# A change to a kernel

A Trainium2 kernel in Tile. Each change is traced through the code before it is run; then its result is given, and at the end why.

## The inputs

From the reference program:

~~~python
D_MODEL = 1024
BATCH = 1
SEQ = 512
DEPTH = 2
N_A_LAYERS = DEPTH // 2
N_B_LAYERS = DEPTH - N_A_LAYERS
HEAD_DIM = 64
MIX_WIDTH = D_MODEL
MEM_HEADS = 4
MEM_WIDTH = MEM_HEADS * HEAD_DIM
MAIN_WIDTH = MIX_WIDTH - MEM_WIDTH
CHUNK = 128
A_GROUPS = 6
A_GROUP_DIM = MAIN_WIDTH // A_GROUPS
FOX_HEADS = MAIN_WIDTH // HEAD_DIM
Q_BLOCK = 128
N_MEM = 256
D_FF = -(-8 * D_MODEL // (3 * 256)) * 256
RMS_EPS = 1e-6
LN_EPS = 1e-5
FORGET_BIAS = 4.0
kernel_name = "yoco_gmlp_fox_memory_hybrid"
_drawn_inputs = setup_inputs
def setup_inputs(seed: int = 0) -> dict:
    key = jax.random.key(seed)
    ks = jax.random.split(key, 24)
    f32 = jnp.float32
    def dense(k, shape, fan_in):
        return jax.random.normal(k, shape, f32) * (fan_in ** -0.5)
    def gain(k, shape):
        return 1.0 + 0.05 * jax.random.normal(k, shape, f32)
    x = jax.random.normal(ks[0], (BATCH, SEQ, D_MODEL), f32)
    mem = jax.random.normal(ks[1], (BATCH, N_MEM, D_MODEL), f32)
    w_shared_kv = jnp.concatenate([
        dense(ks[19], (D_MODEL, 2 * MAIN_WIDTH), D_MODEL),
        0.1 * dense(ks[20], (D_MODEL, FOX_HEADS), D_MODEL)], axis=-1)
    return {
        'x': x,
        'mem': mem,
        'ln_mix_pre': gain(ks[2], (DEPTH, D_MODEL)),
        'ln_mix_post': gain(ks[3], (DEPTH, D_MODEL)),
        'ln_ffn_pre': gain(ks[4], (DEPTH, D_MODEL)),
        'ln_ffn_post': gain(ks[5], (DEPTH, D_MODEL)),
        'ln_mem': gain(ks[6], (DEPTH, D_MODEL)),
        'w_mem_kv': dense(ks[7], (DEPTH, D_MODEL, 2 * MEM_WIDTH), D_MODEL),
        'w_out': dense(ks[8], (DEPTH, MIX_WIDTH, D_MODEL), MIX_WIDTH),
        'w_ffn_gate': dense(ks[9], (DEPTH, D_MODEL, D_FF), D_MODEL),
        'w_ffn_up': dense(ks[10], (DEPTH, D_MODEL, D_FF), D_MODEL),
        'w_ffn_down': dense(ks[11], (DEPTH, D_FF, D_MODEL), D_FF),
        'w_in_a': dense(ks[12], (N_A_LAYERS, D_MODEL, 2 * MAIN_WIDTH + MEM_WIDTH), D_MODEL),
        'w_spatial': dense(ks[13], (N_A_LAYERS, A_GROUPS, CHUNK, CHUNK), CHUNK),
        'b_spatial': 1.0 + 0.05 * jax.random.normal(ks[14], (N_A_LAYERS, A_GROUPS, CHUNK), f32),
        'ln_v_g': gain(ks[15], (N_A_LAYERS, MAIN_WIDTH)),
        'ln_v_b': 0.02 * jax.random.normal(ks[16], (N_A_LAYERS, MAIN_WIDTH), f32),
        'ln_shared': gain(ks[17], (D_MODEL,)),
        'w_shared_kv': w_shared_kv,
        'b_forget': FORGET_BIAS + 0.1 * jax.random.normal(ks[18], (FOX_HEADS,), f32),
        'w_in_b': dense(ks[21], (N_B_LAYERS, D_MODEL, MAIN_WIDTH + MEM_WIDTH), D_MODEL),
    }
def setup_inputs(seed=0):
    import zlib
    import numpy as np
    out = dict(_drawn_inputs(seed))
    spreads = {}
    factors = {'ln_mem': 5.18,
     'ln_v_b': 5.969,
     'b_forget': 28.472,
     'b_spatial': 2.788,
     'ln_v_g': 4.021,
     'ln_shared': 8.0}
    for name, (base, spread) in spreads.items():
        noise = np.random.default_rng([zlib.crc32(name.encode()), seed]).standard_normal(out[name].shape)
        drawn = base * np.exp(spread * noise) if base else spread * noise
        out[name] = jnp.asarray(drawn.astype(out[name].dtype))
    for name, factor in factors.items():
        out[name] = (out[name] * factor).astype(out[name].dtype)
    return out
~~~

## The kernel

This version passes the check below.

~~~python
from contextlib import ExitStack
import concourse.bass as bass
import concourse.tile as tile
from concourse import mybir
from concourse._compat import with_exitstack
F32 = mybir.dt.float32
F32R = mybir.dt.float32r
AF = mybir.ActivationFunctionType
ALU = mybir.AluOpType
AX = mybir.AxisListType
PSUM = bass.MemoryType.PSUM
P = 128
T = 512
D = 1024
KT = 8
TB = T // P
NMEM = 256
MAIN = 768
NG = 6
HID = 22
HEADS = 12
MH = 4
RMS_EPS = 1e-6
LN_EPS = 1e-5
NEG = -1.0e30
G_MIX_PRE, G_MIX_POST, G_FFN_PRE, G_FFN_POST, G_MEM, G_SHARED = 0, 2, 4, 6, 8, 10
HALVES = ((0, 256), (256, 512))
FULL = (0, 512)
ORDER = (6, 7, 0, 1, 2, 3, 4, 5)
@with_exitstack
def hybrid(ctx: ExitStack, tc: tile.TileContext, i: dict, out: bass.AP):
    nc = tc.nc
    cp = ctx.enter_context(tc.tile_pool(name="const", bufs=1))
    ap = ctx.enter_context(tc.tile_pool(name="acts", bufs=32))
    yp = ctx.enter_context(tc.tile_pool(name="plain", bufs=12))
    tp = ctx.enter_context(tc.tile_pool(name="temps", bufs=4))
    wp = ctx.enter_context(tc.tile_pool(name="weights", bufs=4))
    sp = ctx.enter_context(tc.tile_pool(name="small", bufs=8))
    pp = ctx.enter_context(tc.tile_pool(name="psum", bufs=3, space=PSUM))
    n_of = {}
    last_load = [None]
    def name(s):
        n_of[s] = n_of.get(s, 0) + 1
        return f"{s}_{n_of[s]}"
    def act(s, dt=F32R, shape=(P, T)):
        return ap.tile(list(shape), dt, tag="a", name=name(s))
    def plain(s, shape=(P, T), dt=F32):
        return yp.tile(list(shape), dt, tag="y", name=name(s))
    def prob(s, shape=(P, T)):
        return tp.tile(list(shape), F32, tag="p", name=name(s), bufs=6)
    def temp(s, shape=(P, T), tag="t", bufs=4, dt=F32):
        return tp.tile(list(shape), dt, tag=tag, name=name(s), bufs=bufs)
    def small(s, n=4, dt=F32):
        return sp.tile([P, n], dt, tag=f"s{n}", name=name(s))
    def ps(tag, shape=(P, T), s="ps"):
        return pp.tile(list(shape), F32, tag=tag, name=name(s), bufs=2 if tag == "tr" else 3)
    V, A, PE, G = nc.vector, nc.scalar, nc.tensor, nc.gpsimd
    gains = cp.tile([P, 11 * 8 + 8], F32, name="gains")
    nc.scalar.dma_start(gains, i["gains"])
    def gain(block, k):
        c = block * KT + k
        return gains[:, c : c + 1]
    ident = cp.tile([P, P], F32, name="ident")
    tmp = temp("ones")
    V.memset(tmp, 1.0)
    G.affine_select(out=ident, in_=tmp[:, :P], pattern=[[1, P]], compare_op=ALU.is_equal,
                    fill=0.0, base=0, channel_multiplier=-1)
    tri = cp.tile([P, T], F32R, name="tri")
    G.affine_select(out=tri, in_=tmp, pattern=[[1, T]], compare_op=ALU.is_ge,
                    fill=0.0, base=0, channel_multiplier=-1)
    ident_r = cp.tile([P, P], F32R, name="ident_r")
    V.tensor_copy(ident_r, ident)
    neg_f = temp("neg_f")
    V.memset(neg_f, 0.0)
    G.affine_select(out=neg_f[:, :P], in_=neg_f[:, :P], pattern=[[-1, P]], compare_op=ALU.is_ge,
                    fill=NEG, base=0, channel_multiplier=1)
    neg = cp.tile([P, P], F32R, name="neg")
    V.tensor_copy(neg, neg_f[:, :P])
    avg = cp.tile([P, 1], F32, name="avg")
    V.memset(avg, 1.0 / D)
    mhalf = cp.tile([P, 4], F32, name="mhalf")
    V.memset(mhalf, -0.5)
    def prepared(src, shape, eng=None):
        kt, w = shape
        n = kt * w
        raw = wp.tile([P, 1024], F32, tag="raw", name=name("raw"), bufs=2)
        dst = raw[:, :n].rearrange("p (a b) -> p a b", a=src.shape[1]) if len(src.shape) == 3 else raw[:, :n]
        last_load[0] = nc.sync.dma_start(dst, src)
        return weight_parts(raw, shape, eng)
    def weight_parts(raw, shape, eng=None):
        kt, w = shape
        n = kt * w
        hi = wp.tile([P, 1024], F32R, tag="hi", name=name("whi"))
        lo = wp.tile([P, 1024], F32R, tag="lo", name=name("wlo"))
        A.copy(hi[:, :n], raw[:, :n])
        (eng or V).tensor_sub(lo[:, :n], raw[:, :n], hi[:, :n])
        return [(hi[:, d : d + w], lo[:, d : d + w]) for d in range(0, n, w)]
    def mm3(o, w, x, start, stop):
        PE.matmul(o, w[0], x[0], start=start, stop=False)
        PE.matmul(o, w[0], x[1], start=False, stop=False)
        PE.matmul(o, w[1], x[0], start=False, stop=stop)
    def group(ws, xs, cols, tags, nk=KT, order=None, what="ps"):
        c0, c1 = cols
        outs = [ps(t, (P, c1 - c0), s=what) for t in tags]
        order = order or range(nk)
        for n, k in enumerate(order):
            for w, o in zip(ws, outs):
                mm3(o, w[k], (xs[k][0][:, c0:c1], xs[k][1][:, c0:c1]), n == 0, n == nk - 1)
        return outs
    def later(src_dst):
        with tc.issue_after(last_load[0].ins):
            for dst, src in src_dst:
                nc.sync.dma_start(dst, src)
    def split(src, hi, lo):
        A.copy(hi, src)
        V.tensor_sub(lo, src, hi)
    def scaled_parts(src, g, hi, lo):
        A.activation(hi, src, AF.Copy, scale=g)
        V.scalar_tensor_tensor(out=lo, in0=src, scalar=g, in1=hi, op0=ALU.mult, op1=ALU.subtract)
    def mean_cols(acc, tbs, st):
        for tb in tbs:
            PE.matmul(st[:, tb : tb + 1], acc[:, tb * P : (tb + 1) * P], avg, start=True, stop=True)
    def broadcast(r4, tbs, o, c0):
        for tb in tbs:
            PE.matmul(o[:, tb * P - c0 : (tb + 1) * P - c0], r4[:, tb : tb + 1].to_broadcast([P, P]),
                      ident, start=True, stop=True)
    def rsqrt(dst, src, n):
        G.tensor_tensor(out=dst, in0=src, in1=mhalf[:, :n], op=ALU.pow)
    class Norm:
        def __init__(self, s, width=T):
            self.acc = tp.tile([P, width], F32, tag="acc", name=name(f"acc_{s}"), bufs=2)
            self.r4 = small("r4")
            self.seen = {}
        def add(self, src, cols, eng=None):
            c0, c1 = cols
            if cols not in self.seen:
                self.seen[cols] = True
                A.activation(self.acc[:, c0:c1], src, AF.Square)
            else:
                sq = temp("sq", (P, 256), "sq", 3)
                A.activation(sq[:, : c1 - c0], src, AF.Square)
                (eng or G).tensor_add(self.acc[:, c0:c1], self.acc[:, c0:c1], sq[:, : c1 - c0])
        def finish(self, cols, extra=None):
            c0, c1 = cols
            tbs = range(c0 // P, c1 // P)
            t0, t1 = c0 // P, c1 // P
            st = ps("tr", (P, 4), s="st")
            mean_cols(self.acc, tbs, st)
            v = small("var")
            if extra is not None:
                e2 = small("e2")
                V.tensor_mul(e2[:, t0:t1], extra[:, t0:t1], extra[:, t0:t1])
                V.tensor_mul(v[:, t0:t1], st[:, t0:t1], e2[:, t0:t1])
                V.tensor_scalar_add(v[:, t0:t1], v[:, t0:t1], RMS_EPS)
            else:
                V.tensor_scalar_add(v[:, t0:t1], st[:, t0:t1], RMS_EPS)
            rsqrt(self.r4[:, t0:t1], v[:, t0:t1], t1 - t0)
            if extra is not None:
                V.tensor_mul(self.r4[:, t0:t1], self.r4[:, t0:t1], extra[:, t0:t1])
        def spread(self, cols, dst=None):
            c0, c1 = cols
            rb = ps("tr", (P, c1 - c0), s="rb")
            broadcast(self.r4, range(c0 // P, c1 // P), rb, c0)
            if dst is None:
                return rb
            V.tensor_copy(dst[:, c0:c1], rb)
    h = cp.tile([P, KT, T], F32, name="h")
    rbc = cp.tile([P, T], F32, name="rbc")
    def normed_parts(block, k, cols, hi, lo):
        c0, c1 = cols
        scaled_parts(h[:, k, c0:c1], gain(block, k), hi[:, c0:c1], lo[:, c0:c1])
    def parts(s):
        return [(act(f"{s}hi"), act(f"{s}lo")) for _ in range(KT)]
    mem_kv = []
    rmem = cp.tile([P, NMEM], F32, name="rmem")
    r4m = cp.tile([P, 2], F32, name="r4m")
    def load_mem():
        tiles = [plain("mem", (P, 2, NMEM)) for _ in range(KT // 2)]
        later([(t, i["mem"][:, 2 * k2 : 2 * k2 + 2, :]) for k2, t in enumerate(tiles)])
        return [tiles[k // 2][:, k % 2, :] for k in range(KT)]
    def mem_stats(memt):
        nm = Norm("mem", NMEM)
        for k in range(KT):
            nm.add(memt[k], (0, NMEM))
        nm.finish((0, NMEM))
        nm.spread((0, NMEM), rmem)
        V.tensor_copy(r4m, nm.r4[:, :2])
    def mem_project(layer, memt):
        xs = []
        for k in range(KT):
            t = act("mparts", shape=(P, 2, NMEM))
            scaled_parts(memt[k], gain(G_MEM + layer, k), t[:, 0, :], t[:, 1, :])
            xs.append((t[:, 0, :], t[:, 1, :]))
        keys = []
        for m in range(2):
            w = prepared(i["w_mem_k"][layer, m], (KT, P))
            [o] = group([w], xs, (0, NMEM), ["mm"])
            kf = temp("memk", (P, NMEM))
            V.tensor_mul(kf, o, rmem)
            hi = cp.tile([P, NMEM], F32R, tag=f"memk_hi{m}", name=f"memk_hi{layer}{m}")
            lo = cp.tile([P, NMEM], F32R, tag=f"memk_lo{m}", name=f"memk_lo{layer}{m}")
            split(kf, hi, lo)
            keys.append((hi, lo))
        vals = []
        ws = [prepared(i["w_mem_v"][layer, kh], (4, 256)) for kh in range(2)]
        for mt in range(2):
            o = ps("mm", (P, 256), s="memv")
            for k in range(KT):
                w = ws[k // 4][k % 4]
                mm3(o, (xs[k][0][:, mt * P : (mt + 1) * P], xs[k][1][:, mt * P : (mt + 1) * P]),
                    w, k == 0, k == KT - 1)
            vf = temp("memv", (P, 256))
            V.tensor_scalar_mul(vf, o, r4m[:, mt : mt + 1])
            hi = cp.tile([P, 2, 192], F32R, tag=f"memv_hi{mt}", name=f"memv_hi{layer}{mt}")
            lo = cp.tile([P, 2, 192], F32R, tag=f"memv_lo{mt}", name=f"memv_lo{layer}{mt}")
            value_parts(vf.rearrange("p (a b) -> p a b", a=2), hi, lo)
            vals.append((hi, lo))
        return keys, vals
    def value_parts(src, hi, lo):
        G.memset(hi[:, :, 64:128].bitcast(F32), 0.0)
        G.memset(lo[:, :, 64:128].bitcast(F32), 0.0)
        for j in range(2):
            s = src[:, :, j * 64 : (j + 1) * 64]
            a, b = hi[:, :, j * 128 : j * 128 + 64], lo[:, :, j * 128 : j * 128 + 64]
            A.copy(a, s)
            V.tensor_sub(b, s, a)
    def store(src, mixed, m):
        mixed[m] = act("mixedhi"), act("mixedlo")
        split(src, *mixed[m])
    class Softmax:
        def __init__(self):
            self.nmx, self.sm = small("nmx"), small("sm")
            self.p, self.tr = {}, {}
        def weigh(self, tb, lg, p):
            c = slice(tb, tb + 1)
            V.reduce_max(out=self.nmx[:, c], in_=lg, axis=AX.X, negate=True)
            A.activation(p, lg, AF.Exp, bias=self.nmx[:, c], accum_out=self.sm[:, c])
            self.p[tb] = p
        def norm(self, tb):
            c, p = slice(tb, tb + 1), self.p[tb]
            V.reciprocal(self.sm[:, c], self.sm[:, c])
            V.tensor_scalar_mul(p, p, self.sm[:, c])
        def turn(self, n, pieces):
            tr = ps("tr", s="tr")
            hi, lo = temp("pT", dt=F32R), temp("pT", dt=F32R)
            for at, src in enumerate(pieces):
                PE.transpose(tr[:, at * P : (at + 1) * P], src, ident)
            w = len(pieces) * P
            split(tr[:, :w], hi[:, :w], lo[:, :w])
            self.tr[n] = hi, lo
    class MemHead(Softmax):
        def __init__(self, layer, pr, j, q, shared, dst):
            super().__init__()
            self.kv, self.pr, self.j, self.q, self.shared, self.dst = mem_kv[layer], pr, j, q[pr], shared, dst
            self.blocks = (0, 1)
        def logits(self, tb):
            if tb % 2:
                self.two = prob("mp", (P, 2, NMEM))
            lg = ps("lg", (P, NMEM), s="mlg")
            r, c = slice(64 * self.j, 64 * self.j + 64), slice(tb * P, (tb + 1) * P)
            q, k = self.q, self.kv[0][self.pr]
            mm3(lg, (q[0][r, c], q[1][r, c]), (k[0][r, :], k[1][r, :]), True, True)
            self.weigh(tb, lg, self.two[:, tb % 2, :])
        def transpose(self, b):
            self.turn(b, [self.p[tb][:, b * P : (b + 1) * P] for tb in range(TB)])
        def values(self, b):
            if self.j == 0 and b == 0:
                self.shared.append(ps("lg", s="mo"))
            v = self.kv[1][b]
            c = slice(64 * self.j, 64 * self.j + 128)
            mm3(self.shared[0], (v[0][:, self.pr, c], v[1][:, self.pr, c]), self.tr[b],
                (self.j, b) == (0, 0), (self.j, b) == (1, 1))
            if (self.j, b) == (1, 1):
                store(self.shared[0], self.dst, 6 + self.pr)
    class FoxHead(Softmax):
        TURNS = ((0,), (1, 3), (2,))
        def __init__(self, pr, j, shared, pad, cL, cR, dst):
            super().__init__()
            self.pr, self.j, self.shared, self.pad, self.cL, self.cR, self.dst = pr, j, shared, pad, cL, cR, dst
            self.blocks = (0, 1, 2)
        def logits(self, tb):
            q, kk = self.shared["qk"]
            n_h = 2 * self.pr + self.j
            r = slice(64 * self.j, 64 * self.j + 64)
            p0, t3 = 32 * (n_h % 4), n_h // 4
            n = (tb + 1) * P
            c = slice(tb * P, n)
            lg = ps("mm" if tb == 0 else "lg", s="lg")
            PE.matmul(lg[:, :n], q[0][r, c], kk[0][r, :n], start=True, stop=False)
            PE.matmul(lg[:, :n], q[0][r, c], kk[1][r, :n], start=False, stop=False)
            PE.matmul(lg[:, :n], q[1][r, c], kk[0][r, :n], start=False, stop=False)
            PE.matmul(lg[:, :n], self.cL[t3][p0 : p0 + 12, c], self.cR[p0 : p0 + 12, :n], start=False,
                      stop=False, tile_position=(p0, 0))
            PE.matmul(lg[:, c], ident_r, neg, start=False, stop=True)
            if tb:
                self.room = prob("p")
            if tb == 2:
                self.beside = self.room
            at = 384 if tb == 0 else 0
            self.weigh(tb, lg[:, :n], (self.beside if tb == 0 else self.room)[:, at : at + n])
        def transpose(self, b):
            self.turn(b, [self.p[tb][:, sb * P : (sb + 1) * P] for sb in self.TURNS[b] for tb in range(sb, TB)])
        def values(self, b):
            if self.j == 0 and b == 0:
                self.shared["o"] = ps("mm", s="o")
            o, at = self.shared["o"], 0
            c = slice(64 * self.j, 64 * self.j + 128)
            for sb in self.TURNS[b]:
                n = T - sb * P
                x = tuple(t[:, at : at + n] for t in self.tr[b])
                mm3(o[:, sb * P :], (self.pad[0][:, sb, c], self.pad[1][:, sb, c]), x,
                    (self.j, sb) == (0, 0), (self.j, sb) == (1, 2))
                at += n
            if (self.j, b) == (1, 2):
                store(o, self.dst, self.pr)
    def attend(heads, before={}):
        prev = None
        for n, u in enumerate(list(heads) + [None]):
            if n in before:
                before[n]()
            r = prev
            for what in ("T0", "S3", "T1", "S2", "N3", "S1", "N2", "V0", "S0", "N1", "T2", "V1", "N0", "V2"):
                x = int(what[1])
                if what[0] in "SN":
                    if u:
                        (u.logits if what[0] == "S" else u.norm)(x)
                elif r and x in r.blocks:
                    (r.transpose if what[0] == "T" else r.values)(x)
            prev = u
    def mem_heads(layer, q, mixed):
        heads = []
        for pr in range(2):
            shared = []
            heads += [MemHead(layer, pr, j, q, shared, mixed) for j in range(2)]
        return heads
    def layer_a():
        a = parts("a")
        pre = Norm("x")
        wq = []
        for k in range(KT):
            nc.sync.dma_start(h[:, k, :], i["x"][:, k, :])
            normed_parts(G_MIX_PRE, k, FULL, *a[k])
            for c0, c1 in HALVES:
                pre.add(h[:, k, c0:c1], (c0, c1))
            if k in (1, 5):
                wq.append(prepared(i["w_a_q"][len(wq)], (KT, P)))
        for cols in HALVES:
            pre.finish(cols)
            pre.spread(cols, rbc)
        with tc.tile_pool(name="sgu", bufs=1) as lp:
            lng = lp.tile([P, MAIN], F32, name="lng")
            lnb = lp.tile([P, MAIN], F32, name="lnb")
            bsp = lp.tile([P, NG, P], F32, name="bsp")
            q = [scaled_queries(group([w], a, FULL, ["mm"])[0], rbc) for w in wq]
            memt = load_mem()
            mem_stats(memt)
            mem_kv.append(mem_project(0, memt))
            mixed = [None] * KT
            attend(mem_heads(0, q, mixed))
            vg = {}
            for j in range(3):
                ws = [prepared(i["w_a_v"][j, kh], (4, 256)) for kh in range(2)]
                for tp2 in range(2):
                    o = ps("mm", (P, 2, 256), s="v")
                    vt = plain("vg", (P, 2, 256))
                    for n in range(2):
                        c = slice((2 * tp2 + n) * P, (2 * tp2 + n + 1) * P)
                        for k in range(KT):
                            w = ws[k // 4][k % 4]
                            mm3(o[:, n, :], (a[k][0][:, c], a[k][1][:, c]), w, k == 0, k == KT - 1)
                        tk = 2 * tp2 + n
                        A.activation(vt[:, n, :], o[:, n, :], AF.Gelu_apprx_tanh,
                                     scale=pre.r4[:, tk : tk + 1])
                    vg[j, tp2] = vt
            later([(lng, i["ln_v_g"].partition_broadcast(P)), (lnb, i["ln_v_b"].partition_broadcast(P)),
                   (bsp.rearrange("p a b -> p (a b)"), i["b_sp"].partition_broadcast(P))])
            us = []
            for m in range(NG):
                w = prepared(i["w_a_u"][m], (KT, P))
                [o] = group([w], a, FULL, ["mm"])
                us.append(plain("u"))
                V.tensor_mul(us[m], o, rbc)
                A.activation(us[m], us[m], AF.Gelu_apprx_tanh)
            wsf = wp.tile([P, 1024], F32, tag="raw", name="wsf", bufs=2)
            later([(wsf[:, :MAIN].rearrange("p (a b) -> p a b", a=NG), i["w_sp"])])
            G.affine_select(out=wsf[:, :MAIN].rearrange("p (a b) -> p a b", a=NG),
                            in_=wsf[:, :MAIN].rearrange("p (a b) -> p a b", a=NG), pattern=[[0, NG], [1, P]],
                            compare_op=ALU.is_ge, fill=0.0, base=0, channel_multiplier=-1)
            ws = weight_parts(wsf, (NG, P))
            mv = lp.tile([P, TB, 2], F32, name="mv")
            for tk in range(TB):
                st = sp.tile([P, 3, 6], F32, tag="bn", name=name("bn"))
                for j in range(3):
                    V.bn_stats(out=st[:, j, :], in_=vg[j, tk // 2][:, tk % 2, :])
                V.bn_aggr(out=mv[:, tk, :], in_=st)
            rv = small("rv")
            V.tensor_scalar_add(rv, mv[:, :, 1], LN_EPS)
            rsqrt(rv, rv, 4)
            vp = {}
            for j in range(3):
                c = slice(j * 256, (j + 1) * 256)
                for tp2 in range(2):
                    vt = vg[j, tp2]
                    for n in range(2):
                        tk = 2 * tp2 + n
                        V.tensor_scalar(out=vt[:, n, :], in0=vt[:, n, :], scalar1=mv[:, tk, 0:1],
                                        scalar2=rv[:, tk : tk + 1], op0=ALU.subtract, op1=ALU.mult)
                    V.tensor_mul(vt, vt, lng[:, c].unsqueeze(1).to_broadcast([P, 2, 256]))
                    V.tensor_add(vt, vt, lnb[:, c].unsqueeze(1).to_broadcast([P, 2, 256]))
                    hi, lo = act("vhi", shape=(P, 2, 256)), act("vlo", shape=(P, 2, 256))
                    split(vt, hi, lo)
                    vp[j, tp2] = (hi, lo)
            for g in range(NG):
                o = ps("mm", (P, TB, P), s="s")
                for tk in range(TB):
                    hi, lo = vp[g // 2, tk // 2]
                    c = slice((g % 2) * P, (g % 2 + 1) * P)
                    mm3(o[:, tk, :], (hi[:, tk % 2, c], lo[:, tk % 2, c]), ws[g],
                        True, True)
                t = temp("s", (P, TB, P))
                V.tensor_add(t, o, bsp[:, g, :].unsqueeze(1).to_broadcast([P, TB, P]))
                t2 = temp("sgu")
                V.tensor_mul(t2, t.rearrange("p a b -> p (a b)"), us[g])
                store(t2, mixed, g)
        return mixed
    def scaled_queries(o, r):
        f = temp("q")
        V.scalar_tensor_tensor(out=f, in0=o, scalar=0.125, in1=r, op0=ALU.mult, op1=ALU.mult)
        hi, lo = act("qhi"), act("qlo")
        split(f, hi, lo)
        return hi, lo
    def residual(ys, norm, cols, post, pre, xs, extra=None, last=False):
        c0, c1 = cols
        norm.finish(cols, extra)
        rb = norm.spread(cols)
        for k in range(KT):
            t = temp("upd", (P, 256), "upd", 3)
            V.scalar_tensor_tensor(out=t[:, : c1 - c0], in0=ys[k][:, c0:c1], scalar=gain(post, k), in1=rb,
                                   op0=ALU.mult, op1=ALU.mult)
            V.tensor_add(h[:, k, c0:c1], h[:, k, c0:c1], t[:, : c1 - c0])
            if last:
                nc.sync.dma_start(out[:, k, c0:c1], h[:, k, c0:c1])
            else:
                normed_parts(pre, k, cols, *xs[k])
    def next_norm(norm, cols, dst):
        c0, c1 = cols
        for k in range(KT):
            norm.add(h[:, k, c0:c1], cols)
        norm.finish(cols)
        norm.spread(cols, dst)
    def halves(xs, weights, nk, order, evac):
        ws = [weights(m) for m in range(4, KT)]
        for cols in HALVES:
            for m, w in enumerate(ws, 4):
                [o] = group([w], xs, cols, ["mm" if m % 2 else "lg"], nk, order)
                evac(m, o, cols)
    def mix_out(layer, mixed):
        norm = Norm(f"mix{layer}")
        ys = [plain("y") for _ in range(KT)]
        def evac(m, o, cols):
            c0, c1 = cols
            V.tensor_copy(ys[m][:, c0:c1], o)
            norm.add(o, cols, V)
        def weights(m):
            return prepared(i["w_out"][layer, m], (KT, P))
        for m in range(4):
            [o] = group([weights(m)], mixed, FULL, ["mm" if m % 2 else "lg"], order=ORDER)
            V.tensor_copy(ys[m], o)
            for c0, c1 in HALVES:
                norm.add(ys[m][:, c0:c1], (c0, c1))
        halves(mixed, weights, KT, ORDER, evac)
        return norm, ys
    def boundary(norm, ys, post, extra, pre, nnorm, dst, lead):
        xs = parts("xs")
        run = lead(xs)
        for cols in HALVES:
            residual(ys, norm, cols, post, pre, xs, extra)
            c0, c1 = cols
            for k in range(KT):
                nnorm.add(h[:, k, c0:c1], cols)
            nnorm.finish(cols)
            nnorm.spread(cols, dst)
            run(cols)
        return xs
    def feed_forward(layer, mix_norm, mix_ys, extra=None):
        nnorm = Norm(f"pre{layer}")
        norm = Norm(f"ffn{layer}")
        rb = rbc
        groups = ((0, 8), (8, 16), (16, 22))
        def hidden(gate, up, f, cols):
            c0, c1 = cols
            n = c1 - c0
            gr = temp("gr")
            V.tensor_mul(gr[:, :n], gate, rb[:, c0:c1])
            s = temp("silu")
            A.activation(s[:, :n], gr[:, :n], AF.Silu)
            ff = temp("f")
            V.tensor_mul(ff[:, :n], up, s[:, :n])
            split(ff[:, :n], f[0][:, c0:c1], f[1][:, c0:c1])
        def blocks(m, eng=None):
            return [prepared(i[n][layer, m], (KT, P), eng) for n in ("w_gate", "w_up")]
        fs = []
        def lead(xs):
            fs.extend((act("fhi"), act("flo")) for _ in range(2))
            ws = blocks(0) + blocks(1, G)
            def run(cols):
                outs = group(ws, xs, cols, ["mm", "lg"] * 2)
                for m in range(2):
                    hidden(outs[2 * m], outs[2 * m + 1], fs[m], cols)
            return run
        a = boundary(mix_norm, mix_ys, G_MIX_POST + layer, None, G_FFN_PRE + layer, nnorm, rb, lead)
        ys = [plain("y") for _ in range(KT)]
        for gi, (k0, k1) in enumerate(groups):
            for m in range(k0 + len(fs), k1):
                fs.append((act("fhi"), act("flo")))
                outs = [group([w], a, FULL, [t])[0] for w, t in zip(blocks(m), ("mm", "lg"))]
                hidden(*outs, fs[-1], FULL)
            nk = k1 - k0
            final = gi == len(groups) - 1
            if final and extra:
                extra()
            def down(m):
                return prepared(i["w_down"][layer, m][:, k0:k1, :], (nk, P))
            def evac(m, o, cols):
                y = ys[m][:, cols[0] : cols[1]]
                if gi == 0:
                    A.copy(y, o)
                else:
                    V.tensor_add(y, o, y)
            for m in range(4 if final else KT):
                [o] = group([down(m)], fs, FULL, ["mm" if m % 2 else "lg"], nk)
                evac(m, o, FULL)
                if final:
                    for c0, c1 in HALVES:
                        norm.add(ys[m][:, c0:c1], (c0, c1))
            def last_evac(m, o, cols):
                evac(m, o, cols)
                norm.add(ys[m][:, cols[0] : cols[1]], cols, V)
            if final:
                halves(fs, down, nk, None, last_evac)
            fs = []
        return norm, ys, nnorm.r4
    def layer_b(norm, ys, extra, fp):
        bnorm = Norm("b")
        r4b = bnorm.r4
        qm = [(act("qhi"), act("qlo")) for _ in range(2)]
        qs = [plain("q") for _ in range(6)]
        def queries(m, o, cols):
            c0, c1 = cols
            f = qs[m] if m < 6 else temp("q")
            V.scalar_tensor_tensor(out=f[:, c0:c1], in0=o, scalar=0.125, in1=rbc[:, c0:c1],
                                   op0=ALU.mult, op1=ALU.mult)
            if m >= 6:
                split(f[:, c0:c1], qm[m - 6][0][:, c0:c1], qm[m - 6][1][:, c0:c1])
        def lead(xs):
            first = (6, 7, 0, 1)
            ws = [prepared(i["w_b_q"][m], (KT, P), G if m < 6 else None) for m in first]
            def run(cols):
                for m, o in zip(first, group(ws, xs, cols, ["mm", "lg"] * 2)):
                    queries(m, o, cols)
            return run
        a = boundary(norm, ys, G_FFN_POST, extra, G_MIX_PRE + 1, bnorm, rbc, lead)
        for m in range(2, 6):
            [o] = group([prepared(i["w_b_q"][m], (KT, P))], a, FULL, ["mm" if m % 2 else "lg"])
            queries(m, o, FULL)
        mixed = [None] * KT
        padded = [[fp.tile([P, TB, 192], F32R, name=f"pad{n}{x}") for x in range(2)] for n in range(2)]
        for t in padded[0] + padded[1]:
            G.memset(t[:, :, 64:128].bitcast(F32), 0.0)
        s_act = parts("s")
        for k in range(KT):
            normed_parts(G_SHARED, k, FULL, *s_act[k])
        attend(mem_heads(1, qm, mixed))
        wf = wp.tile([P, KT, HEADS], F32, tag="wf", name="wf", bufs=1)
        wfh = wp.tile([P, KT, HEADS], F32R, tag="wfh", name="wfh", bufs=1)
        wfl = wp.tile([P, KT, HEADS], F32R, tag="wfl", name="wfl", bufs=1)
        later([(wf, i["w_f"])])
        split(wf, wfh, wfl)
        o = ps("mm", s="f")
        for k in range(KT):
            mm3(o[:HEADS, :], (wfh[:, k, :], wfl[:, k, :]), s_act[k], k == 0, k == KT - 1)
        zr = plain("zr")
        V.tensor_copy(zr[:HEADS, :], o[:HEADS, :])
        zt = ps("tr", (P, TB, HEADS), s="zt")
        for tb in range(TB):
            PE.transpose(zt[:, tb, :], zr[:HEADS, tb * P : (tb + 1) * P], ident[:HEADS, :HEADS])
        bf = cp.tile([P, HEADS], F32, name="bf")
        later([(bf, i["b_f"].partition_broadcast(P))])
        def fsmall(s, dt=F32):
            return sp.tile([P, TB, HEADS], dt, tag="fs", name=name(s), bufs=10)
        z = fsmall("z")
        for tb in range(TB):
            V.scalar_tensor_tensor(out=z[:, tb, :], in0=zt[:, tb, :], scalar=r4b[:, tb : tb + 1], in1=bf,
                                   op0=ALU.mult, op1=ALU.add)
        az, e, w1, l1, c1_ = fsmall("az"), fsmall("e"), fsmall("w1"), fsmall("l1"), fsmall("c1")
        A.activation(az, z, AF.Abs)
        A.activation(e, az, AF.Exp, scale=-1.0)
        V.tensor_scalar_add(w1, e, 1.0)
        A.activation(l1, w1, AF.Ln)
        V.scalar_tensor_tensor(out=c1_, in0=w1, scalar=-1.0, in1=e, op0=ALU.add, op1=ALU.subtract)
        V.reciprocal(w1, w1)
        V.tensor_mul(c1_, c1_, w1)
        V.tensor_sub(l1, l1, c1_)
        lf = fsmall("lf")
        V.scalar_tensor_tensor(out=lf, in0=z, scalar=0.0, in1=l1, op0=ALU.min, op1=ALU.subtract)
        lfh, lfl = fsmall("lfh", F32R), fsmall("lfl", F32R)
        split(lf, lfh, lfl)
        cs = ps("mm", s="cs")
        for tb in range(TB):
            n = T - tb * P
            for part in (lfh, lfl):
                PE.matmul(cs[:HEADS, tb * P :], part[:, tb, :], tri[:, :n],
                          start=(tb == 0 and part is lfh), stop=(tb == TB - 1 and part is lfl))
        ch, cl, nh, nl = (plain(s, dt=F32R) for s in ("ch", "cl", "nh", "nl"))
        A.copy(ch[:HEADS, :], cs[:HEADS, :])
        V.tensor_sub(cl[:HEADS, :], cs[:HEADS, :], ch[:HEADS, :])
        A.activation(nh[:HEADS, :], cs[:HEADS, :], AF.Copy, scale=-1.0)
        V.scalar_tensor_tensor(out=nl[:HEADS, :], in0=cs[:HEADS, :], scalar=-1.0, in1=nh[:HEADS, :],
                               op0=ALU.mult, op1=ALU.subtract)
        cL, cR, one = [act("cL") for _ in range(3)], act("cR"), act("one")
        V.memset(cR.bitcast(F32), 1.0)
        V.memset(one.bitcast(F32), 1.0)
        for t3 in range(3):
            G.memset(cL[t3].bitcast(F32), 0.0)
            own = slice(4 * t3, 4 * t3 + 4)
            for row, src in enumerate((one, one, ch, cl)):
                nc.sync.dma_start(cL[t3][4 * t3 + row :: 32, :].bitcast(F32), src[own, :].bitcast(F32))
            for row, src in enumerate((nh, nl)):
                nc.sync.dma_start(cR[4 * t3 + row :: 32, :].bitcast(F32), src[own, :].bitcast(F32))
        keys, vals = [], {}
        for m in range(6):
            keys.append(act("k", F32))
            [o] = group([prepared(i["w_k"][m], (KT, P))], s_act, FULL, ["mm"])
            V.tensor_mul(keys[m], o, rbc)
        for j in range(3):
            ws = [prepared(i["w_v"][j, kh], (4, 256)) for kh in range(2)]
            for t2 in range(2):
                vf = plain("vf", (P, 2, 256))
                for n in range(2):
                    tk = 2 * t2 + n
                    o = ps("mm", (P, 256), s="v")
                    c = slice(tk * P, (tk + 1) * P)
                    for k in range(KT):
                        mm3(o, (s_act[k][0][:, c], s_act[k][1][:, c]), ws[k // 4][k % 4], k == 0, k == KT - 1)
                    V.tensor_scalar_mul(vf[:, n, :], o, r4b[:, tk : tk + 1])
                vals[j, t2] = vf
        heads, before = [], {}
        for pr in range(6):
            shared, pad = {}, padded[pr % 2]
            before[max(len(heads) - 1, 0)] = lambda pr=pr, shared=shared, pad=pad: pair_parts(pr, shared, pad)
            heads += [FoxHead(pr, j, shared, pad, cL, cR, mixed) for j in range(2)]
        def pair_parts(pr, shared, pad):
            q, kk = [(act("hi"), act("lo")) for _ in range(2)]
            split(qs[pr], *q)
            split(keys[pr], *kk)
            for t2 in range(2):
                src = vals[pr // 2, t2][:, :, (pr % 2) * P : (pr % 2 + 1) * P]
                for x in range(2):
                    a, b = (t[:, 2 * t2 : 2 * t2 + 2, 128 * x : 128 * x + 64] for t in pad)
                    A.copy(a, src[:, :, 64 * x : 64 * x + 64])
                    G.tensor_sub(b, src[:, :, 64 * x : 64 * x + 64], a)
            shared["qk"] = q, kk
        attend(heads, before)
        return mixed
    mixed = layer_a()
    norm, ys = mix_out(0, mixed)
    norm, ys, extra = feed_forward(0, norm, ys, lambda: mem_kv.append(mem_project(1, load_mem())))
    with tc.tile_pool(name="fox", bufs=1) as fp:
        mixed = layer_b(norm, ys, extra, fp)
    norm, ys = mix_out(1, mixed)
    norm, ys, extra = feed_forward(1, norm, ys)
    for cols in HALVES:
        residual(ys, norm, cols, G_FFN_POST + 1, None, None, extra, last=True)
def _blocks(w):
    k, m = w.shape
    return w.reshape(k // P, P, m // P, P).transpose(2, 1, 0, 3)
def _moving(w):
    m = w.shape[1]
    return w.reshape(2, 4, P, m // 256, 256).transpose(3, 0, 2, 1, 4)
def kernel(**inputs):
    import numpy as np
    import concourse.bacc as bacc
    from concourse.bass_utils import run_bass_kernel_spmd
    x = {k: np.asarray(v) for k, v in inputs.items()}
    col = lambda v: v.reshape(KT, P).T
    tokens = lambda v: v[0].T.reshape(KT, P, -1).transpose(1, 0, 2)
    gains = [col(x[n][l]) for n in ("ln_mix_pre", "ln_mix_post", "ln_ffn_pre", "ln_ffn_post", "ln_mem")
             for l in range(2)] + [col(x["ln_shared"]), np.zeros((P, 8), np.float32)]
    in_a, skv, in_b = x["w_in_a"][0], x["w_shared_kv"], x["w_in_b"][0]
    flat = lambda w: w.reshape(*w.shape[:-2], -1)
    stack = lambda f, w: np.stack([f(w[l]) for l in range(2)])
    arrays = {
        "x": tokens(x["x"]),
        "mem": tokens(x["mem"]),
        "gains": np.concatenate(gains, axis=1),
        "w_a_u": flat(_blocks(in_a[:, :MAIN])),
        "w_a_v": flat(_moving(in_a[:, MAIN : 2 * MAIN])),
        "w_a_q": flat(_blocks(in_a[:, 2 * MAIN :])),
        "w_mem_k": stack(lambda w: flat(_blocks(w[:, :256])), x["w_mem_kv"]),
        "w_mem_v": stack(lambda w: flat(_moving(w[:, 256:])[0]), x["w_mem_kv"]),
        "w_out": stack(lambda w: flat(_blocks(w)), x["w_out"]),
        "w_gate": stack(lambda w: flat(_blocks(w)), x["w_ffn_gate"]),
        "w_up": stack(lambda w: flat(_blocks(w)), x["w_ffn_up"]),
        "w_down": stack(_blocks, x["w_ffn_down"]),
        "w_k": flat(_blocks(skv[:, :MAIN])),
        "w_v": flat(_moving(skv[:, MAIN : 2 * MAIN])),
        "w_f": skv[:, 2 * MAIN :].reshape(KT, P, HEADS).transpose(1, 0, 2),
        "w_b_q": flat(_blocks(in_b)),
        "w_sp": x["w_spatial"][0].transpose(2, 0, 1),
        "b_sp": x["b_spatial"][0].reshape(-1),
        "ln_v_g": x["ln_v_g"][0],
        "ln_v_b": x["ln_v_b"][0],
        "b_f": x["b_forget"],
    }
    arrays = {f"in_{n}": np.ascontiguousarray(a) for n, a in arrays.items()}
    nc = bacc.Bacc("TRN2", target_bir_lowering=False, num_devices=1)
    aps = {n[3:]: nc.dram_tensor(n, a.shape, mybir.dt.from_np(a.dtype), kind="ExternalInput").ap()
           for n, a in arrays.items()}
    out = nc.dram_tensor("out", (P, KT, T), F32, kind="ExternalOutput").ap()
    with tile.TileContext(nc) as tc:
        hybrid(tc, aps, out)
    r = run_bass_kernel_spmd(nc, [arrays], core_ids=[0])
    got = r.results[0]["out"]
    return np.ascontiguousarray(got.transpose(1, 0, 2).reshape(D, T).T[None])
~~~

## The check

Each version is built for the chip and then run in the instruction-level simulator with its race detector on. The run must end, and the outputs must be finite and agree with the reference within bounds. A version can fail by a data race, a semaphore race, a deadlock, NaN or inf, wrong values, a read of memory that it has not written, or a refusal by the build. The simulator fills memory that was never written with NaN and refuses most reads of bytes that still belong to an earlier tile. Tile gives a tile its slot at its first write; tiles of one tag take their slots in the order in which the code first writes them, while other ready work may be reordered; a deadlock over slots is found when the kernel is built. The race detector takes semaphore waits and drains, with what follows from them, as order. Queue order serves between TensorE's matmuls and transposes, except in the row-tile case below; on another engine it does not order a compute instruction's write after an earlier compute instruction's read, whatever the distance. It also counts as data races, when nothing orders them, two engines on one PSUM bank and 32-partition quadrant, reads included; two matmuls from different row tiles of one tiling mode into one bank and quadrant; and two Pool instructions in which different Q7 cores both read or both write the same 16 partitions, the cores being counted from each operand's start partition. A wait on an engine's compute instruction covers its earlier compute instructions. Most reads of SBUF or PSUM bytes last written under another tensor's name are refused, padding included.

## Change 1, to the kernel above

~~~diff
--- before.py
+++ after.py
@@ -31,7 +31,7 @@
 def hybrid(ctx: ExitStack, tc: tile.TileContext, i: dict, out: bass.AP):
     nc = tc.nc
     cp = ctx.enter_context(tc.tile_pool(name="const", bufs=1))
-    ap = ctx.enter_context(tc.tile_pool(name="acts", bufs=32))
+    ap = ctx.enter_context(tc.tile_pool(name="acts", bufs=37))
     yp = ctx.enter_context(tc.tile_pool(name="plain", bufs=12))
     tp = ctx.enter_context(tc.tile_pool(name="temps", bufs=4))
     wp = ctx.enter_context(tc.tile_pool(name="weights", bufs=4))
@@ -197,10 +197,9 @@
             [o] = group([w], xs, (0, NMEM), ["mm"])
             kf = temp("memk", (P, NMEM))
             V.tensor_mul(kf, o, rmem)
-            hi = cp.tile([P, NMEM], F32R, tag=f"memk_hi{m}", name=f"memk_hi{layer}{m}")
-            lo = cp.tile([P, NMEM], F32R, tag=f"memk_lo{m}", name=f"memk_lo{layer}{m}")
-            split(kf, hi, lo)
-            keys.append((hi, lo))
+            both = act("memk", shape=(P, 2, NMEM))
+            keys.append((both[:, 0, :], both[:, 1, :]))
+            split(kf, *keys[m])
         vals = []
         ws = [prepared(i["w_mem_v"][layer, kh], (4, 256)) for kh in range(2)]
         for mt in range(2):
@@ -211,8 +210,7 @@
                     w, k == 0, k == KT - 1)
             vf = temp("memv", (P, 256))
             V.tensor_scalar_mul(vf, o, r4m[:, mt : mt + 1])
-            hi = cp.tile([P, 2, 192], F32R, tag=f"memv_hi{mt}", name=f"memv_hi{layer}{mt}")
-            lo = cp.tile([P, 2, 192], F32R, tag=f"memv_lo{mt}", name=f"memv_lo{layer}{mt}")
+            hi, lo = act("memv", shape=(P, 2, 192)), act("memv", shape=(P, 2, 192))
             value_parts(vf.rearrange("p (a b) -> p a b", a=2), hi, lo)
             vals.append((hi, lo))
         return keys, vals
@@ -285,7 +283,7 @@
             p0, t3 = 32 * (n_h % 4), n_h // 4
             n = (tb + 1) * P
             c = slice(tb * P, n)
-            lg = ps("mm" if tb == 0 else "lg", s="lg")
+            lg = ps("lg", s="lg")
             PE.matmul(lg[:, :n], q[0][r, c], kk[0][r, :n], start=True, stop=False)
             PE.matmul(lg[:, :n], q[0][r, c], kk[1][r, :n], start=False, stop=False)
             PE.matmul(lg[:, :n], q[1][r, c], kk[0][r, :n], start=False, stop=False)
@@ -313,20 +311,25 @@
                 at += n
             if (self.j, b) == (1, 2):
                 store(o, self.dst, self.pr)
-    def attend(heads, before={}):
-        prev = None
+    def attend(heads, before={}, between={}):
+        r = None
         for n, u in enumerate(list(heads) + [None]):
             if n in before:
                 before[n]()
-            r = prev
-            for what in ("T0", "S3", "T1", "S2", "N3", "S1", "N2", "V0", "S0", "N1", "T2", "V1", "N0", "V2"):
+            more = list(between.get(n, ()))
+            for what in ("T0", "S3", "T1", "S2", "N3", "F0", "S1", "N2", "V0", "S0", "N1", "T2", "V1", "N0", "F1", "V2"):
                 x = int(what[1])
-                if what[0] in "SN":
+                if what[0] == "F":
+                    if more:
+                        more.pop(0)()
+                elif what[0] in "SN":
                     if u:
                         (u.logits if what[0] == "S" else u.norm)(x)
                 elif r and x in r.blocks:
                     (r.transpose if what[0] == "T" else r.values)(x)
-            prev = u
+            for f in more:
+                f()
+            r = u
     def mem_heads(layer, q, mixed):
         heads = []
         for pr in range(2):
@@ -570,7 +573,21 @@
         s_act = parts("s")
         for k in range(KT):
             normed_parts(G_SHARED, k, FULL, *s_act[k])
-        attend(mem_heads(1, qm, mixed))
+        keys, vals, wv = [], {}, {}
+        def key_block(m):
+            keys.append(act("k", F32))
+            [o] = group([prepared(i["w_k"][m], (KT, P))], s_act, FULL, ["mm"])
+            V.tensor_mul(keys[m], o, rbc)
+        def value_block(j, tk):
+            if tk == 0:
+                wv[j] = [prepared(i["w_v"][j, kh], (4, 256)) for kh in range(2)]
+            if tk % 2 == 0:
+                vals[j, tk // 2] = plain("vf", (P, 2, 256))
+            o = ps("mm", (P, 256), s="v")
+            c = slice(tk * P, (tk + 1) * P)
+            for k in range(KT):
+                mm3(o, (s_act[k][0][:, c], s_act[k][1][:, c]), wv[j][k // 4][k % 4], k == 0, k == KT - 1)
+            V.tensor_scalar_mul(vals[j, tk // 2][:, tk % 2, :], o, r4b[:, tk : tk + 1])
         wf = wp.tile([P, KT, HEADS], F32, tag="wf", name="wf", bufs=1)
         wfh = wp.tile([P, KT, HEADS], F32R, tag="wfh", name="wfh", bufs=1)
         wfl = wp.tile([P, KT, HEADS], F32R, tag="wfl", name="wfl", bufs=1)
@@ -611,13 +628,14 @@
             for part in (lfh, lfl):
                 PE.matmul(cs[:HEADS, tb * P :], part[:, tb, :], tri[:, :n],
                           start=(tb == 0 and part is lfh), stop=(tb == TB - 1 and part is lfl))
-        ch, cl, nh, nl = (plain(s, dt=F32R) for s in ("ch", "cl", "nh", "nl"))
-        A.copy(ch[:HEADS, :], cs[:HEADS, :])
-        V.tensor_sub(cl[:HEADS, :], cs[:HEADS, :], ch[:HEADS, :])
-        A.activation(nh[:HEADS, :], cs[:HEADS, :], AF.Copy, scale=-1.0)
-        V.scalar_tensor_tensor(out=nl[:HEADS, :], in0=cs[:HEADS, :], scalar=-1.0, in1=nh[:HEADS, :],
-                               op0=ALU.mult, op1=ALU.subtract)
-        cL, cR, one = [act("cL") for _ in range(3)], act("cR"), act("one")
+        cc = plain("cc", dt=F32R)
+        ch, cl, nh, nl = (cc[32 * n : 32 * n + HEADS, :] for n in range(4))
+        A.copy(ch, cs[:HEADS, :])
+        V.tensor_sub(cl, cs[:HEADS, :], ch)
+        A.activation(nh, ch, AF.Copy, scale=-1.0)
+        V.tensor_sub(nl, ch, cs[:HEADS, :])
+        cL, one = [act("cL") for _ in range(3)], act("one")
+        cR = tp.tile([P, T], F32R, tag="acc", name="cR", bufs=2)
         V.memset(cR.bitcast(F32), 1.0)
         V.memset(one.bitcast(F32), 1.0)
         for t3 in range(3):
@@ -627,23 +645,9 @@
                 nc.sync.dma_start(cL[t3][4 * t3 + row :: 32, :].bitcast(F32), src[own, :].bitcast(F32))
             for row, src in enumerate((nh, nl)):
                 nc.sync.dma_start(cR[4 * t3 + row :: 32, :].bitcast(F32), src[own, :].bitcast(F32))
-        keys, vals = [], {}
-        for m in range(6):
-            keys.append(act("k", F32))
-            [o] = group([prepared(i["w_k"][m], (KT, P))], s_act, FULL, ["mm"])
-            V.tensor_mul(keys[m], o, rbc)
-        for j in range(3):
-            ws = [prepared(i["w_v"][j, kh], (4, 256)) for kh in range(2)]
-            for t2 in range(2):
-                vf = plain("vf", (P, 2, 256))
-                for n in range(2):
-                    tk = 2 * t2 + n
-                    o = ps("mm", (P, 256), s="v")
-                    c = slice(tk * P, (tk + 1) * P)
-                    for k in range(KT):
-                        mm3(o, (s_act[k][0][:, c], s_act[k][1][:, c]), ws[k // 4][k % 4], k == 0, k == KT - 1)
-                    V.tensor_scalar_mul(vf[:, n, :], o, r4b[:, tk : tk + 1])
-                vals[j, t2] = vf
+        pieces = [lambda j=j, tk=tk: value_block(j, tk) for j in range(3) for tk in range(TB)]
+        attend(mem_heads(1, qm, mixed), between={n: [pieces.pop(0) for _ in range(2 + (n < 2))] for n in range(5)})
+        key_block(0)
         heads, before = [], {}
         for pr in range(6):
             shared, pad = {}, padded[pr % 2]
@@ -660,7 +664,7 @@
                     A.copy(a, src[:, :, 64 * x : 64 * x + 64])
                     G.tensor_sub(b, src[:, :, 64 * x : 64 * x + 64], a)
             shared["qk"] = q, kk
-        attend(heads, before)
+        attend(heads, before, {n: [lambda m=m: key_block(m) for m in ms] for n, ms in enumerate(((1, 2), (3, 4), (5,)))})
         return mixed
     mixed = layer_a()
     norm, ys = mix_out(0, mixed)
~~~

### Trace

1. Hunks in order.
 - Pool `acts` goes from 32 to 37 slots (tag "a", 2 KiB each).
 - `mem_project` keys move from const tiles to one `act("memk", shape=(P, 2, NMEM))` per m.
 - Memory values move to `act("memv", shape=(P, 2, 192))`, two per mt.
 - Fox `logits` takes PSUM tag "lg" for every tb.
 - `attend` gains `between` and the marks F0 and F1.
 - `key_block` and `value_block` become closures, called from attention.
 - `ch, cl, nh, nl` become four row bands of one plain tile `cc`, and the nh and nl formulas change.
 - `cR` moves from tag "a" to tag "acc".
 - The memory attention of layer b now follows the forget-gate work. Key blocks 1 to 5 run inside the fox attention.

2. Space. Five slots of 2048 B add 10240 B. The const tags removed are memk_hi0/1 and memk_lo0/1, 4 x 1024 = 4096 B, and memv_hi0/1 and memv_lo0/1, 4 x 1536 = 6144 B. Their sum is also 10240 B, and the tags were shared by both layers, so each counted once. `cc` and `cR` use existing slots. The net change is zero bytes.

3. Tag "a", layer a. During `mem_project(0)`, a holds 16, the queries 4, mparts 8, memk 2 and memv 4, which makes 34 of 37. In attention mparts are gone and mixed adds 4: 30. In the gating part, a 16 + mixed 4 + vp 12 = 32, and a's last reads are the u groups, written earlier. With a gone, the other 12 mixed tiles make 28. No shortage arises.

4. Tag "a", feed-forward 0. `extra()` runs after the last group's fs: a 16 + fs 12 + mparts 8 + memk 2 + memv 4 = 42. Is that a cycle? The 38th tile is the second memk. It needs one release from a, whose last reads are the gate and up groups, earlier in the code and not dependent on memory keys. They finish without it, so this is only a pause.

5. Tag "a", layer b. At `s_act`: memory keys and values 6 + xs 16 + qm 4 + s_act 16 = 42. The later s_act tiles wait for xs, whose last reads are the `range(2, 6)` queries before them. Afterwards 6 + 4 + 16 = 26 remain. `one` and three cL make 30, and four mixed tiles 34 at most. After the memory heads 16 + 3 + 4 = 23 remain, with `key_block(0)` 24.

6. Fox trips.
 - n=0: `pair_parts(0)` adds 4 and frees key 0, giving 27. Keys 1 and 2 make 29.
 - n=1: `pair_parts(1)` adds 4, and key 1 goes: 32. Keys 3 and 4 make 34.
 - n=2: pair 0's four parts are free after the logits of n=1, giving 30. Key 5 makes 31 and mixed[0] makes 33, with s_act still counted. s_act goes after key block 5, its last reader, which comes before mixed[0].
 - n=3: `pair_parts(2)` reads key 2, written at n=0. Later, pr=3 at n=5 reads key 3, pr=4 at n=7 key 4, and pr=5 at n=9 key 5.

 Each key is written before its pair in code order, and the peak is 34, or 35 if a release is late.

7. Tag "y". Six qs plus zr plus cc are live before attention, and six vf follow. zr and cc are released by transposes and DMAs that do not depend on vf. The settled total is exactly 12 of 12. Values are complete at n=4 of the memory heads: the counts 3+3+2+2+2 equal the 12 pieces, so every `vals[j, t2]` exists before `pair_parts`. The lambdas bind `j=j, tk=tk` and `m=m`, so no late binding occurs.

8. Weights. `wv[j]` holds two hi/lo pairs across four pieces, and tag "hi" has 4 slots. Between tk=0 and tk=3 no other `prepared` call occurs, since memory heads load nothing. The next j takes the other two slots, and j=2 waits for j=0, whose last matmul is earlier.

9. PSUM. Tags tr 2 + mm 3 + lg 3 = 8 banks. In memory heads "lg" holds `mo` plus two rotating logits, while `value_block` uses "mm". In fox heads "lg" carries only logits, each read by `reduce_max` and `Exp` before reuse, and "mm" holds one `o` plus key blocks. At most one `o` is open: pair p's opens at V0 of n=2p+1 and is stored at V2 of n=2p+2. Do two row tiles (rows 0 and 64) meet in one lg bank? A slot's reuse waits on its readers, and those waited for the earlier matmuls, so they are ordered.

10. `cc`. Bands start at partitions 0, 32, 64 and 96, 12 rows each. `V.tensor_sub(cl, cs[:HEADS, :], ch)` has one PSUM and one SBUF input, within the Trainium skill's limit of one PSUM tensor input for VectorE. Only one input is SBUF, so the hang condition about two SBUF inputs in different quadrants cannot arise. Values: nh = -ch, the same as rounding -cs if rounding is symmetric; in any case nl = ch - cs = -cs - nh restores the residue. The DMAs read `src[own, :]`, rows 4*t3 to 4*t3+3 of a band, all inside the 12 written ones.

11. `cR` in "acc", two slots. The sequence is acc_ffn0, acc_b, cR, acc_mix1, acc_pre1, acc_ffn1. cR takes acc_ffn0's slot, done after the residual. acc_mix1 takes acc_b's. acc_pre1 waits for the last fox logits, which precede it. `V.memset(cR.bitcast(F32), 1.0)` fills all 128 rows before the DMAs overwrite their rows, so no stale bytes of a Norm are read.

12. Memory tiles. `split(kf, *keys[m])` fills both halves of `both`. `value_parts` writes columns 0 to 64, 64 to 128 and 128 to 192, so a reused slot has no unwritten column within the 192 wide view; the slot's last 512 B belong to no view.

13. Small tags. r4b is read by `value_block` while four memory heads take eight "s4" tiles. Is one slot short? Each head's nmx and sm are finished with when its norm steps end, so seven remaining slots serve two tiles at a time. The "t" tag is untouched by the inserted blocks.

14. Weighing. No fault was found. The riskiest places are tag "y" at 12 of 12 and tag "a" oversubscribed at `s_act`. Releases come from earlier code in both cases: the transposes and DMAs of zr and cc, and the query groups of `range(2, 6)`. The forecast is a pass, with remaining doubt about the builder's slot scheduling.

Verdict before the run: it passes the check (chance of passing: 85 in 100).

### Result

The version passed the check.

## Why change 1 passed

A near version deadlocked:

~~~text
DeadlockException: Deadlock detected!
Tile hi_2_6171 (needed by I-6175, InstTensorCopy from kernel.py::115) is waiting for a slot of tag 'a' of pool 'acts' (bufs=32); all of that tag's slots are held by cL_1_5551, cL_2_5552, cL_3_5553, cR_1_5554, hi_1_6169, k_1_5579, k_2_5635, k_3_5720, k_4_5812, k_5_5907, k_6_5984, lo_1_6170, mixedhi_10_6023, mixedhi_9_5868, mixedlo_10_6024, mixedlo_9_5869, shi_1_5438, shi_2_5440, shi_3_5442, shi_4_5444, shi_5_5446, shi_6_5448, shi_7_5450, shi_8_5452, slo_1_5439, slo_2_5441, slo_3_5443, slo_4_5445, slo_5_5447, slo_6_5449, slo_7_5451, slo_8_5453.
[cut]
~~~

From that version to this one (the hunks that bear on the fault; 2 others are left out):

~~~diff
--- before.py
+++ after.py
@@ -32,5 +32,5 @@
     nc = tc.nc
     cp = ctx.enter_context(tc.tile_pool(name="const", bufs=1))
-    ap = ctx.enter_context(tc.tile_pool(name="acts", bufs=32))
+    ap = ctx.enter_context(tc.tile_pool(name="acts", bufs=37))
     yp = ctx.enter_context(tc.tile_pool(name="plain", bufs=12))
     tp = ctx.enter_context(tc.tile_pool(name="temps", bufs=4))
@@ -631,11 +629,12 @@
                 PE.matmul(cs[:HEADS, tb * P :], part[:, tb, :], tri[:, :n],
                           start=(tb == 0 and part is lfh), stop=(tb == TB - 1 and part is lfl))
-        ch, cl, nh, nl = (plain(s, dt=F32R) for s in ("ch", "cl", "nh", "nl"))
-        A.copy(ch[:HEADS, :], cs[:HEADS, :])
-        V.tensor_sub(cl[:HEADS, :], cs[:HEADS, :], ch[:HEADS, :])
-        A.activation(nh[:HEADS, :], cs[:HEADS, :], AF.Copy, scale=-1.0)
-        V.scalar_tensor_tensor(out=nl[:HEADS, :], in0=cs[:HEADS, :], scalar=-1.0, in1=nh[:HEADS, :],
-                               op0=ALU.mult, op1=ALU.subtract)
-        cL, cR, one = [act("cL") for _ in range(3)], act("cR"), act("one")
+        cc = plain("cc", dt=F32R)
+        ch, cl, nh, nl = (cc[32 * n : 32 * n + HEADS, :] for n in range(4))
+        A.copy(ch, cs[:HEADS, :])
+        V.tensor_sub(cl, cs[:HEADS, :], ch)
+        A.activation(nh, ch, AF.Copy, scale=-1.0)
+        V.tensor_sub(nl, ch, cs[:HEADS, :])
+        cL, one = [act("cL") for _ in range(3)], act("one")
+        cR = tp.tile([P, T], F32R, tag="acc", name="cR", bufs=2)
         V.memset(cR.bitcast(F32), 1.0)
         V.memset(one.bitcast(F32), 1.0)
@@ -647,8 +646,7 @@
             for row, src in enumerate((nh, nl)):
                 nc.sync.dma_start(cR[4 * t3 + row :: 32, :].bitcast(F32), src[own, :].bitcast(F32))
+        pieces = [lambda j=j, tk=tk: value_block(j, tk) for j in range(3) for tk in range(TB)]
+        attend(mem_heads(1, qm, mixed), between={n: [pieces.pop(0) for _ in range(2 + (n < 2))] for n in range(5)})
         key_block(0)
-        attend(mem_heads(1, qm, mixed), between={n: [lambda m=n + 1: key_block(m)] for n in range(5)})
-        for tk in range(TB):
-            value_block(0, tk)
         heads, before = [], {}
         for pr in range(6):
@@ -667,6 +665,5 @@
                     G.tensor_sub(b, src[:, :, 64 * x : 64 * x + 64], a)
             shared["qk"] = q, kk
-        pieces = [(j, tk) for j in (1, 2) for tk in range(TB)]
-        attend(heads, before, {n: [lambda x=x: value_block(*x) for x in pieces[2 * n : 2 * n + 2]] for n in range(4)})
+        attend(heads, before, {n: [lambda m=m: key_block(m) for m in ms] for n, ms in enumerate(((1, 2), (3, 4), (5,)))})
         return mixed
     mixed = layer_a()
~~~

The riskiest place is tag "a" when `pair_parts` asks for its four tiles while `s_act` is still held. In the near version all six keys were made before the fox heads, and the values of j = 1 and 2 were left for n = 0 to 3. Its message lists 16 s tiles, six k, four mixed, three cL, cR, hi_1 and lo_1: 32 of 32.

`k_1` is freed only by the split that needs `hi_2`. The s tiles are freed only by the last value blocks. Those take "mm" banks after pair 0's `o`, which needs logits made from `hi_2`; this link is likely, since the message is cut.

Here `pieces` places all values in the memory attention, and `key_block(0)` alone precedes `pair_parts(0)`. At the same point 16 + 3 + 4 + 1 = 24 tiles are held, and the four new ones make 28. Later `s_act` readers are only key blocks 1 to 5, and the count reaches 34, or 35 with a late release, under 37. `cR` in tag "acc" saves one more.

The rule, that a tile waits for a slot of its tag at first write and tags fill in code order, comes from the stated check and the message.

On a chip. No chip run of this version is shown, and a pass in the simulator leaves that open.

The trace in hindsight. The forecast was right. Step 6 decided it: 27, 29, 32, 34, then 30, 31, 33 recount correctly. The bound of 35 also holds, because `mixed[0]` cannot be stored before pair 0's logits are done.

The sums of steps 2 to 5 (10240 B; 34; 42; 42, 26, 30, 34, 23) and the 3+3+2+2+2 pieces of step 7 stand.

Step 14 named `s_act` and tag "y" as riskiest; the near run points rather at the `pair_parts` of step 6, which the trace had already closed. The result settles the doubt about slot scheduling, for the build and simulator only. No second fault was named.

To carry over. When work is interleaved into attention, count a tag's slots at each later request, and where the count exceeds the tag's `bufs`, check that enough held tiles have last readers that do not themselves wait, through data or a tag's order, on that request.
